# A change to a kernel

A Trainium2 kernel in raw Bass. Each change is traced through the code before it is run; then its result is given, and at the end why.

## The inputs

From the reference program:

~~~python
D_MODEL = 1024
BATCH = 1
SEQ = 256
DEPTH = 2
CHUNK = 64
EPS = 1e-6
GM_WIDTH = 1024
GM_GROUPS = 4
GM_BLOCK = 128
MLA_HEADS = 8
MLA_NOPE = 128
MLA_ROPE = 64
MLA_VDIM = 128
MLA_QK_DIM = MLA_NOPE + MLA_ROPE
MLA_Q_RANK = 384
MLA_KV_RANK = 256
MLA_WIDTH = MLA_HEADS * MLA_VDIM
ROPE_THETA = 10000.0
Q_BLOCK = 128
LRU_WIDTH = 1280
LRU_BLOCKS = 16
LRU_BW = LRU_WIDTH // LRU_BLOCKS
LRU_C = 8.0
CONV_W = 4
IN_SIZES = (GM_WIDTH, GM_WIDTH, GM_WIDTH, MLA_Q_RANK, MLA_KV_RANK, MLA_ROPE, MLA_WIDTH,
            LRU_WIDTH, LRU_WIDTH, D_MODEL, D_MODEL, D_MODEL)
N_IN = sum(IN_SIZES)
N_A = DEPTH // 2
N_B = DEPTH - N_A
POOL_WINDOWS = (2, 4, 8, 16)
POOL_GROUP = D_MODEL // len(POOL_WINDOWS)
N_HEADS = 16
HEAD_DIM = 64
N_KV_GROUPS = 4
HEADS_PER_GROUP = N_HEADS // N_KV_GROUPS
CMP_STRIDE = 16
CMP_LEN = 2 * CMP_STRIDE
CMP_HIDDEN = 128
SLC_BLOCK = 64
N_SELECT = 16
WINDOW = 512
Q_BLOCK_2 = 64
N_BRANCH = 3
ROPE_THETA_2 = 500000.0
ROT_DIM = HEAD_DIM // 4
D_FF = 2816
def setup_inputs(seed=0):
    out = dict(first_inputs(seed))
    for name, value in second_inputs(seed + 1).items():
        if name != "x":
            out[name + "_2"] = value
    return out
def setup_inputs(seed=0):
    import zlib
    import numpy as np
    out = dict(_drawn_inputs(seed))
    spreads = {}
    factors = {'gm_ln_g': 4.464,
     'gm_ln_b': 4.127,
     'gm_bs': 3.979,
     'mla_q_norm_g': 8.0,
     'mla_kv_norm_g': 8.0,
     'lru_b_a': 42.332,
     'lru_b_x': 24.612,
     'norm_kv_2': 8.0,
     'cmp_pos_k_2': 8.0,
     'cmp_pos_v_2': 4.129,
     'ffn_conv_b_2': 4.882,
     'norm_ple_2': 8.0}
    for name, (base, spread) in spreads.items():
        noise = np.random.default_rng([zlib.crc32(name.encode()), seed]).standard_normal(out[name].shape)
        drawn = base * np.exp(spread * noise) if base else spread * noise
        out[name] = __import__('jax').numpy.asarray(drawn.astype(out[name].dtype))
    for name, factor in factors.items():
        out[name] = (out[name] * factor).astype(out[name].dtype)
    return out
~~~

## The kernel

This version passes the check below. Parts that the changes do not touch are left out, as marked.

~~~python
import math
from collections import defaultdict
from contextlib import ExitStack
import numpy as np
import concourse.bass as bass
from concourse import mybir
F32 = mybir.dt.float32
F32R = mybir.dt.float32r
I32 = mybir.dt.int32
ACT = mybir.ActivationFunctionType
ALU = mybir.AluOpType
AX = mybir.AxisListType
P = 128
D = 1024
TOK = 256
TT = TOK // P
KT = D // P
# ... lines 18 to 24 left out
LT = LRU // P
# ... lines 26 to 38 left out
SW = 256
PIECE = 1024
RING = 6
SHIFT = 16
# ... lines 43 to 48 left out
ROW2 = {}
_at = 2 * P
for _name, _n in (("mix", L * KT), ("kv", KT), ("ffn", L * KT), ("ple", L * KT), ("posk", 16), ("posv", 16)):
    ROW2[_name] = _at
# ... lines 53 to 80 left out
SLOTS = STEPS = weight_slots()
PROJ_C = [(0, 2), (2, 4), (6, 4)]
DOWN = [(0, 2)] + [(2 + 4 * n, 4) for n in range(5)]
# ... lines 84 to 88 left out
def halves(k):
    return (0, (k + 1) // 2), ((k + 1) // 2, k)
# ... lines 91 to 144 left out
ROW = {}
# ... lines 146 to 164 left out
    def value(self, key, more=0):
        return self.n[key] + more
    def given(self, key, k=1):
        self.n[key] += k
        return k
    def taken(self, key, k=1):
        self.n[key] += k
        return self.n[key]
    def bank(self, ring, j=0):
        return (self.n[ring] + j) % 4 + (0 if ring == "J" else 4)
    def turn(self, ring, j=0):
        return (self.n[ring] + j) // 4 + 1
    def go(self, key, k):
        self.n[key] += k
def program(nc, slots, ins, out):
    ctx = ExitStack()
    with ctx:
# ... lines 182 to 191 left out
        def kb(n):
# ... lines 193 to 203 left out
        h_hi = sb("h_hi", [P, KT, TOK], F32R)
        h_lo = sb("h_lo", [P, KT, TOK], F32R)
        m = sb("m", [P, KT, TOK])
        w_hi = [sb(f"w_hi{b}", [P, PIECE + SHIFT], F32R) for b in range(RING)]
        landing = overlay([(f"raw{b}", [P, PIECE + SHIFT], F32) for b in range(RING)])
        raw = [landing[f"raw{b}"] for b in range(RING)]
        w_lo = [sb(f"w_lo{b}", [P, PIECE + SHIFT], F32R) for b in range(RING)]
        hf = sb("hf", [P, 2, TOK])
        o = overlay(
# ... lines 213 to 237 left out
            [kb(17), ("ident_r", [P, P], F32R), ("causal_r", [P, P], F32R), ("rtmp", [P, 2, TOK], F32),
             ("om", [P, 2, TT, 256], F32), ("otmp", [P, 2, 256], F32), ("Tc", [P, TT, NH, 16], F32)],
            [kb(28), ("q2", [P, KT, TOK], F32), ("kr2", [P, 4, TOK], F32), ("kz", [P, 2, 4, 2, TOK], F32),
             ("h2_hi", [P, KT, TOK], F32R), ("h2_lo", [P, KT, TOK], F32R), ("gtT", [P, TOK], F32), ("tcT", [P, NG, TOK], F32),
             kb(1), ("w1", [P, 2, 16, P], F32), ("cc", [P, 2 * NG + 1, TOK], F32), ("w2", [P, 2, P], F32), ("ge", [P, 4, 60], F32),
             ("ang", [P, 4, TOK], F32), ("vcz", [P, NG, 256], F32)],
            [kb(56), ("t1T", [P, 4, 4, P], F32), ("t0T", [P, 4, 2, P], F32)],
            [kb(78), ("T1", [P, 2, 4, 2, TOK], F32), ("T0", [P, 2, 4, 2, P], F32)],
            [kb(103), (None, [P, 496], F32), ("TcP", [P, TT, NH, 32], F32)],
        )
        ps = [ctx.enter_context(nc.psum_tensor(f"bank{b}", [P, 512], F32)) for b in range(8)]
        sems = {n: ctx.enter_context(nc.semaphore(n)) for n in (
            [f"raw_full{b}" for b in range(RING)] + ["hi_done", "w_split", "w_begun"]
            + [f"full{b}" for b in range(8)] + [f"free{b}" for b in range(8)]
            + ["const_in", "const_first", "x_in0", "x_in1", "post_in", "final_in", "rows_zero", "rows_in", "rows_first", "rows_pool", "par_ready", "x_part", "sq_part",
               "sq_bias", "root", "inverse", "xs_ready",
               "h_hi_done", "h_ready", "act_part", "dve_step", "act_step", "conv_ready", "cq_raw", "cq_f", "c_hi_done",
               "c_ready", "ms_c", "rstd_c", "kr_raw", "kr_ready", "qr_raw", "q_ready", "kv_ready", "gate_zero",
               "gate_in", "gate_used", "attn_dead", "s_ready", "p_exp", "p_ready", "pT_ready", "zb_ready", "y_f",
               "y_hi_done", "y_ready", "yc_f", "yc_hi_done", "yc_ready", "ln_sq", "ln_rstd", "m_hi_done", "v_ready", "ln_in", "ws_in", "wsT_ready", "vn_ready", "u_dead", "ln_part",
               "tanh_ready", "gates_ready", "sqrt_ask", "sqrt_done", "m_f", "m_ready", "gate_ready", "decay_part",
# ... lines 259 to 265 stand in the diff
        q, qr, kn, vm, kr, krz, xc, zc = o["q"], o["qr"], o["kn"], o["vm"], o["kr"], o["krz"], o["xc"], o["zc"]
        S1, S0, p0T, p1T, zb, yb_hi, yb_lo = (o[k] for k in ("S1", "S0", "p0T", "p1T", "zb", "yb_hi", "yb_lo"))
        vT, lng, lnb, uz, yc_hi, yc_lo = (o[k] for k in ("vT", "lng", "lnb", "uz", "yc_hi", "yc_lo"))
        rec = o["rec"]
# ... lines 270 to 277 left out
        y2_hi, y2_lo, ua, ug, sg = (o[k] for k in ("y2_hi", "y2_lo", "ua", "ug", "sg"))
# ... lines 279 to 288 left out
        def piece_of(slot, half):
            piece = 2 * slot + half
            k0, k1 = halves(SLOTS[slot][0])[half]
            return piece, piece % RING, (k1 - k0) * SLOTS[slot][1]
        def weights(t, slot, b, size=PIECE):
            first = place(slot) if b % 2 == 0 else SHIFT - place(slot)
            return t[b][:, first:first + size]
# ... lines 296 to 298 left out
        def _(sp):
            w = Walk(sp, "sp")
            def load(j, src):
# ... lines 302 to 304 left out
                for half, (k0, k1) in enumerate(halves(k)):
                    piece, b, size = piece_of(slot, half)
                    if piece >= RING:
                        sp.wait_ge(sems["w_begun"], piece - RING + 2)
                    sp.dma_start(weights(raw, slot, b, size).rearrange("p (k n) -> p k n", n=n), src[:, k0:k1, :])\
                        .then_inc(sems[f"raw_full{b}"], 16)
            def load_query(j, src):
                for half, (c0, c1) in enumerate(((0, NOPE), (NOPE, QKD))):
                    piece, b, size = piece_of(w.n["S"] + j, half)
                    sp.wait_ge(sems["w_begun"], piece - RING + 2)
# ... lines 315 to 325 left out
            for l in range(L):
# ... lines 327 to 349 left out
                def wide_square(label, t, c0):
                    for n in range(2):
                        for k in range(2):
                            load(k, rows_of(t, l, k * 4 * P, 4, c0 + n * 512, 512))
                        w.go("S", 2)
# ... lines 355 to 404 left out
            for t in range(TT):
                for half in range(2):
                    cols = slice(half * 512, (half + 1) * 512)
                    sp.wait_ge(sems["out_ready"], 2 * t + half + 1)
                    sp.dma_start(out[0, t * P:(t + 1) * P, cols], m_t[:, t, cols]).then_inc(sems["stored"], 16)
            sp.wait_ge(sems["stored"], 2 * 16 * TT)
        def layer_rows(l, name):
# ... lines 412 to 414 left out
            src = ins[key][l]
# ... lines 416 to 418 left out
        def credit(pool):
            pool.sem_inc(sems["b_used"], 1)
            pool.sem_inc(sems["f_ready"], 2)
            for b in range(8):
                pool.sem_inc(sems[f"free{b}"], 1)
        @block.gpsimd
        def _(pool):
# ... lines 426 to 438 left out
            def row(first, n, src):
                pool.dma_start(rows[first % P:first % P + n, first // P, :], src).then_inc(sems["rows_in"], 16)
# ... lines 441 to 455 left out
            for l in range(L):
# ... lines 457 to 461 left out
                for g, t in enumerate((ins["lru_w_a"], ins["lru_w_x"])):
                    for pair, r, rb, nr, cc, cb, ncol, b in gate_pieces():
                        src = t[bass.ds(l, 1), b:b + 9:8, rb:rb + nr, cb:cb + ncol].rearrange("a h i j -> i (a h) j")
                        pool.dma_start(wg[r:r + nr, g, :, pair, cc:cc + ncol], src).then_inc(sems["gate_in"], 16)
# ... lines 466 to 480 left out
            pool.dma_start(pool_a[:, :, :], ins["shape_constants"][:, NCONST:NCONST + 4 * 3 * P]
                           .rearrange("p (g n) -> p g n", g=4)).then_inc(sems["pool_in"], 16)
            pool.dma_start(scale_b[:, :], ins["pool_scale_2"].rearrange("l n -> (l n)").partition_broadcast(P))\
                .then_inc(sems["pool_in"], 16)
# ... lines 485 to 495 left out
            pool.memset(vcz[:, :, :], 0.0).then_inc(sems["nsa_zero"], w.given("nsa_zero"))
            pool.wait_ge(sems["nsa_zero"], w.value("nsa_zero"))
# ... lines 498 to 503 left out
        def _(pe):
            w = Walk(pe, "pe")
            def half_ready(slot, half):
                piece, b, _ = piece_of(slot, half)
                pe.wait_ge(sems["w_split"], piece + 1)
                return b
            def begun(mm):
                mm.then_inc(sems["w_begun"], w.given("w_begun"))
            def three(out_, lh, ll, rh, rl, start, stop, begins=False):
                first = pe.matmul(out_, lh, rh, start=start, stop=False)
                if begins:
                    begun(first)
                pe.matmul(out_, lh, rl, start=False, stop=False)
                return pe.matmul(out_, ll, rh, start=False, stop=stop)
            def plain(c0, width=P):
                return lambda t, k, n: t[:, k * n + c0:k * n + c0 + width]
            def features(j, job, cols, act, k0=0, start=True, stop=True, ready=None, tiles=KT,
# ... lines 521 to 524 left out
                banks = [w.bank("J", job + t) for t in range(len(cols))]
                if start:
                    for t, bank in enumerate(banks):
                        pe.wait_ge(free[bank], w.turn("J", job + t))
                parts = [(half, k, ka) for half, (ka, kb) in enumerate(halves(k_tiles)) if half in only
                         for k in range(ka, kb)]
                for half, k, ka in parts:
                    if k == ka:
                        b = half_ready(slot, half)
                    if ready:
                        pe.wait_ge(sems[ready], w.value(ready, k0 + k + 1 - tiles))
                    for t, col in enumerate(cols):
# ... lines 537 to 540 left out
                        if k == parts[-1][1] and stop:
                            mm.then_inc(sems[f"full{banks[t]}"], 1)
            def queries(j, job):
                slot = w.n["S"] + j
                for half, n in ((0, 2), (1, 1)):
                    banks = [w.bank("J", job + 2 * half + t) for t in range(n)]
                    for t, bank in enumerate(banks):
                        pe.wait_ge(free[bank], w.turn("J", job + 2 * half + t))
                    b = half_ready(slot, half)
                    for k in range(3):
                        for t, bank in enumerate(banks):
                            at = (k * n + t) * P
                            mm = three(acc(bank), weights(w_hi, slot, b)[:, at:at + P], weights(w_lo, slot, b)[:, at:at + P],
# ... lines 554 to 556 left out
            def tokens(j, job, act, k0=0, start=True, stop=True, ready=None, tiles=KT, only=(0, 1)):
                slot = w.n["S"] + j
                k_tiles, n = SLOTS[slot]
                banks = [w.bank("J", job + t) for t in range(TT)]
                if start and 0 in only:
                    for t, bank in enumerate(banks):
                        pe.wait_ge(free[bank], w.turn("J", job + t))
                for half in only:
                    ka, kb = halves(k_tiles)[half]
                    b = half_ready(slot, half)
                    for k in range(ka, kb):
                        if ready:
                            pe.wait_ge(sems[ready], w.value(ready, k0 + k + 1 - tiles))
                        for t in range(TT):
                            hi, lo = (a[:, k0 + k, t * P:(t + 1) * P] for a in act)
                            cols = slice((k - ka) * n, (k - ka + 1) * n)
                            mm = three(ps[banks[t]][:, 0:n], hi, lo, weights(w_hi, slot, b)[:, cols], weights(w_lo, slot, b)[:, cols],
# ... lines 574 to 585 stand in the diff
                            b = half_ready(slot, half)
                            first_piece = (j, half) == (parts[0][0], 0)
                            for k in range(ka, kb):
                                hi, lo = (a[:, k0 + k, t * P:(t + 1) * P] for a in act)
                                cols = slice((k - ka) * n, (k - ka + 1) * n)
                                mm = three(ps[bank][:, 0:n], hi, lo, weights(w_hi, slot, b)[:, cols], weights(w_lo, slot, b)[:, cols],
                                           k0 + k == 0, (j, k) == (parts[-1][0], k_tiles - 1),
                                           k == ka and first_piece == (t == 0))
                    mm.then_inc(sems[f"full{bank}"], 1)
            def wide_square(label, act, ready=None, in_turn=False):
                for n in range(2):
                    if n and in_turn:
                        tokens_in_turn([(0, 0), (1, 4)], 2, act)
                    else:
                        for k in range(2):
                            tokens(k, 2 * n, act, k0=4 * k, start=k == 0, stop=k == 1, ready=None if n else ready)
                    w.go("S", 2)
                w.go("J", 4)
            def side(j=0):
                b = w.bank("K", j)
                pe.wait_ge(free[b], w.turn("K", j))
                return b
# ... lines 608 to 614 stand in the diff
                        pe.wait_ge(free[b], w.turn("K", k % 4))
                    if src is not x and k % 4 == 0:
# ... lines 617 to 629 stand in the diff
                b = side()
                for n, src in enumerate(blocks):
                    mm = pe.transpose(ps[b][:, n * P:(n + 1) * P], src, c["ident"])
                filled(mm, b)
            def keys_values(j, job, act):
                slot = w.n["S"] + j
                bs_ = [half_ready(slot, half) for half in range(2)]
                hi, lo = ([weights(t, slot, b).rearrange("p (h n) -> p h n", h=4) for b in bs_] for t in (w_hi, w_lo))
                for t in range(4):
                    bank = w.bank("J", job + t)
                    pe.wait_ge(free[bank], w.turn("J", job + t))
                    for k in range(2):
                        mm = three(acc(bank), hi[k][:, t, 0:NOPE], lo[k][:, t, 0:NOPE],
                                   act[0][:, k, :], act[1][:, k, :], k == 0, k == 1)
                    mm.then_inc(sems[f"full{bank}"], 1)
                for t in range(TT):
                    bank = w.bank("J", job + 4 + t)
                    pe.wait_ge(free[bank], w.turn("J", job + 4 + t))
                    for k in range(2):
                        mm = three(ps[bank][:, :], act[0][:, k, t * P:(t + 1) * P], act[1][:, k, t * P:(t + 1) * P],
                                   hi[k][:, :, NOPE:2 * P], lo[k][:, :, NOPE:2 * P], k == 0, k == 1, t == TT - 1)
                    mm.then_inc(sems[f"full{bank}"], 1)
# ... lines 652 to 662 stand in the diff
                    w.go("S", 2), w.go("J", 4)
                    if l == i == 0:
                        pe.wait_ge(sems["rows_in"], 16 * (ROW_LOADS - len(LAYER_ROWS)))
                        for u in range(3):
# ... lines 667 to 672 left out
                for job, t0, n in ((6, 0, 3), (7, 3, 2)):
                    b = w.bank("J", job)
                    pe.wait_ge(free[b], w.turn("J", job))
# ... lines 676 to 681 left out
                for t in range(LT):
                    rep, o_ = t // 5, t % 5
                    near = [(n, i_) for n, (oo, i_) in enumerate(PAIRS) if oo == o_]
                    for g in range(2):
                        b = side()
# ... lines 687 to 791 left out
                for n in range(2):
                    for j, (k, tiles) in enumerate(PROJ_C):
                        if n == 1 and j == 2:
                            turn_merged(0)
                        tokens(j, 2 * n, (yc_hi, yc_lo), k0=k, start=j == 0, stop=j == 2,
                               ready=None if n else "yc_ready", tiles=LT)
# ... lines 798 to 812 left out
            def ple_product(l):
                pe.wait_ge(sems["p_ready2"], l + 1)
                bs_ = [half_ready(w.n["S"], half) for half in range(2)]
                for u, (n, t) in enumerate(QUARTERS):
                    bank = w.bank("J", u)
                    pe.wait_ge(free[bank], w.turn("J", u))
                    for k in range(2):
                        hi, lo = (a[:, 2 * l + k, t * P:(t + 1) * P] for a in (p_hi, p_lo))
                        cols = slice(n * 512, (n + 1) * 512)
# ... lines 822 to 830 left out
            def pooled(g):
# ... lines 832 to 834 left out
                for t in range(TT):
                    for k in range(2):
                        pe.wait_ge(sems["h_ready"], w.value("h_ready", 2 * g + k + 1 - KT))
                        slot = w.n["S"]
                        cols = slice((2 * (g % 2) + k) * SW, (2 * (g % 2) + k + 1) * SW)
                        tok = slice(t * P, (t + 1) * P)
                        mm = three(ps[bank][:, t * SW:(t + 1) * SW], h_hi[:, 2 * g + k, tok], h_lo[:, 2 * g + k, tok],
                                   weights(w_hi, slot, b)[:, cols], weights(w_lo, slot, b)[:, cols], k == 0, k == 1, g % 2 == 0 and t == 0 and k == 0)
# ... lines 843 to 846 left out
            pe.wait_ge(sems["pool_in"], 32)
            for u, (n, t) in enumerate(TOKEN_MAJOR):
# ... lines 849 to 852 left out
                for f in range(2):
                    g = 2 * n + f
                    o_ = ps[bank][:, f * SW:(f + 1) * SW]
                    for k in range(t + 1):
                        mm = pe.matmul(o_, pool_a[:, g, (t + k) * P:(t + k + 1) * P], pt[:, k, g * SW:(g + 1) * SW],
# ... lines 858 to 863 stand in the diff
                turn_x()
                for i in range(FT // 2):
                    features(0, 0, TWO, h, ready="h_ready")
                    features(1, 2, TWO, h)
                    w.go("S", 2), w.go("J", 4)
                w.go("f_ready", FT)
                for n in range(2):
                    for j, (k, tiles) in enumerate(DOWN[:4] if n else DOWN):
# ... lines 872 to 885 stand in the diff
                assert w.n["K"] == k0 + NSA_AT[name], name
                return side()
            def score_job(name):
                if name not in LATE_SCORES:
                    return job(name)
# ... lines 891 to 897 left out
            def emptied(name):
                if name in LATE_SCORES:
                    b = w.bank("J", LATE_SCORES[name])
                    pe.wait_ge(free[b], w.turn("J", LATE_SCORES[name]) + 1)
                    return
# ... lines 903 to 909 stand in the diff
            pe.wait_ge(sems["pos_set"], 2)
            pe.wait_ge(sems["cc_ready"], w.taken("cc_ready"))
            b = job("hidden")
            for n in range(2):
# ... lines 914 to 916 left out
            filled(mm, b)
            for u in range(2):
                b = job(f"keys{u}")
# ... lines 920 to 922 left out
                filled(mm, b)
            for j in (4, 5):
                tokens(j, 2 * j, h)
            w.go("S", 6), w.go("J", 12)
            h2 = (h2_hi, h2_lo)
            pe.wait_ge(sems["h2_ready"], KT)
# ... lines 929 to 932 left out
            b = job("kc")
# ... lines 934 to 990 left out
            def combine2(g):
                b = score_job(f"C{g}")
                pe.wait_ge(sems["o_ready"], 2 * g + 2)
# ... lines 994 to 1000 left out
            def project2(groups, order, turn=None):
                for g in groups:
                    pe.wait_ge(sems["o_split"], g + 1)
                    for half in range(2):
# ... lines 1005 to 1007 left out
                        for at, (n, t) in enumerate(order):
# ... lines 1009 to 1013 left out
                            cols = slice(n * 512, (n + 1) * 512)
# ... lines 1015 to 1031 left out
            pe.wait_ge(sems["masks_r"], 1)
# ... lines 1033 to 1052 left out
            pe.wait_ge(sems["tc_done"], 1)
# ... lines 1054 to 1077 left out
        def _(act):
            w = Walk(act, "act")
            def hi(j, half, ahead=2):
                slot = w.n["S"] + j + ahead
                if slot < len(SLOTS):
                    piece, b, size = piece_of(slot, half)
                    act.wait_ge(sems[f"raw_full{b}"], landed(piece))
                    act.copy(weights(w_hi, slot, b, size), weights(raw, slot, b, size)).then_inc(sems["hi_done"], 1)
# ... lines 1086 to 1112 left out
            def root(t):
                act.wait_ge(sems["sq_part"], w.value("sq_part"))
                act.wait_ge(sems["sq_bias"], w.taken("sq_bias"))
                act.activation(st[:, 6 + t:7 + t], st[:, 2 * t + 1:2 * t + 2], ACT.Sqrt, bias=st[:, 4 + t:5 + t],
                               scale=1.0 / D).then_inc(sems["root"], w.given("root"))
            def split_h(gain, keep=None):
                for k in range(KT):
                    b = w.bank("K", k % 4)
                    if k < 4:
                        act.wait_ge(full[b], w.turn("K", k))
                    else:
                        act.wait_ge(sems["h_ready"], w.value("h_ready", k - 3))
                    act.activation(h_hi[:, k, :], ps[b][:, (k // 4) * TOK:(k // 4 + 1) * TOK], ACT.Identity, scale=gain(k))\
                        .then_inc(sems["h_hi_done"], w.given("h_hi_done"))
                w.go("h_ready", KT)
                if keep:
                    keep()
                    act.wait_ge(sems["h_ready"], w.value("h_ready"))
                    for k in range(4):
                        act.activation(m[:, k:k + 5:4, :], ps[w.bank("K", k)][:, :].rearrange("p (a n) -> p a n", a=2),
                                       ACT.Identity).then_inc(free[w.bank("K", k)], 1)
# ... lines 1134 to 1139 stand in the diff
            act.wait_ge(sems["const_first"], 16)
            preload(ACT.Sqrt)
            for t in range(TT):
                act.wait_ge(sems[f"x_in{t}"], 16)
                for n in range(2):
                    square_x(n, t)
            hi(0, 0, ahead=0), hi(0, 1, ahead=0)
            w.go("K", 1)
            split_h(lambda k: vec(0, "pre", k))
            hi(1, 0, ahead=0), hi(1, 1, ahead=0)
# ... lines 1150 to 1159 left out
            for l in range(L):
                if l:
                    split_h(lambda k: vec(l, "pre", k))
                    hi(-1, 0), hi(-1, 1)
                for i in range(5):
# ... lines 1165 to 1169 left out
                    for n in range(2):
                        hi(0, n)
                        first_of("J", n, xc[:, dyn(i, 2, n), :], ACT.Identity,
                                 bias=par[:, bass.ds(l * P + (i * 2 + (ROW["cb"] + n)), 1)],
                                 scale=par[:, bass.ds(l * P + (i * 2 + (ROW["cw"] + 3 * LT + n)), 1)])
# ... lines 1175 to 1178 left out
                job = 0
                for j, nt in enumerate((2, 1, 2)):
                    for n in range(2):
                        hi(j, n)
                    for n in range(nt):
                        b = w.bank("J", job)
                        act.wait_ge(full[b], w.turn("J", job))
                        act.activation(m[:, job, :], acc(b), ACT.Square).then_inc(sems["cq_raw"], w.given("cq_raw"))
# ... lines 1187 to 1194 left out
                for t in range(LT):
# ... lines 1196 to 1211 left out
                    act.activation(R[:, t, :], R[:, t, :], ACT.Tanh,
                                          scale=decay[:, bass.ds(l, 1), t])\
# ... lines 1214 to 1370 left out
            def col(r, n=1):
                return par[:, bass.ds(r, n)]
# ... lines 1373 to 1385 left out
            def ffn(l):
# ... lines 1387 to 1392 left out
                for i in range(FT // 2):
                    for s, (dst, c0) in enumerate(((ua, 0), (ug, FT))):
                        for n in range(2):
# ... lines 1396 to 1398 left out
                            first_of("J", 2 * s + n, dst[:, n, :], ACT.Identity,
                                     bias=col(i * 2 + (conv_row(l, 3) + c0 + n)),
                                     scale=col(i * 2 + (conv_row(l, 2) + c0 + n)))
# ... lines 1402 to 1405 left out
                    for n in range(2):
                        act.wait_ge(sems["f_f"], w.taken("f_f"))
                        act.copy(y2_hi[:, dyn(i, 2, n), :], ua[:, n:n + 1, :])\
                            .then_inc(sems["f_hi_done"], w.given("f_hi_done"))
                    w.go("S", 2), w.go("J", 4)
                for n in range(2):
                    for j in range(5 if n else 6):
                        hi(j, 0), hi(j, 1)
                    if n == 0:
                        preload(ACT.Sqrt)
                    for t in range(1 if n else TT):
# ... lines 1417 to 1424 stand in the diff
                    hi(0, 0), hi(0, 1)
                    if n:
                        for t in range(TT):
                            square_part(0, t)
                    else:
                        hi(1, 0), hi(1, 1)
                    for t in range(TT):
                        if n == 0:
                            act.wait_ge(sems["inverse"], w.value("root", t - 1))
                        evac("J", 2 * n + t, G_t[:, t, n * 512:(n + 1) * 512], ACT.Sigmoid, width=512,
                             scale=st[:, 10 + t:11 + t])
# ... lines 1436 to 1445 left out
            k0 = w.n["K"]
            def at(name):
                return NSA_AT[name] - (w.n["K"] - k0)
# ... lines 1449 to 1452 left out
            act.copy(causal_r[:, :], c["causal1"][:, P:TOK]).then_inc(sems["masks_r"], 1)
# ... lines 1454 to 1457 left out
            for j in range(6):
# ... lines 1459 to 1463 left out
                for n in range(2):
# ... lines 1465 to 1467 left out
                    if j < 2:
                        for g_ in range(2):
                            src = ps[b][64 * g_:64 * g_ + 64, 0:TOK]
# ... lines 1471 to 1493 left out
            act.wait_ge(sems["nsa_zero"], 1)
# ... lines 1495 to 1505 left out
            def exps2(g):
                r = g % 2
                for i in range(6):
                    b = w.bank(*score_ring(f"S{g}.{i}"))
                    act.wait_ge(sems["t_max"], w.taken("t_max"))
                    for a in range(2 if i < 4 else 4):
                        if i < 4:
                            dst, src, e = T1[:, r, i, a, :], ps[b][:, a * TOK:(a + 1) * TOK], 8 + 2 * i + a
                        else:
                            dst, src, e = T0[:, r, 2 * (i - 4) + a // 2, a % 2, :], ps[b][:, a * P:(a + 1) * P], 4 * (i - 4) + a
# ... lines 1516 to 1536 left out
            act.wait_ge(sems["tc_ready"], 1)
            act.activation(Tc[:, :, :, :], Tc[:, :, :, :], ACT.Exp).then_inc(sems["tc_exp"], 1)
# ... lines 1539 to 1561 left out
        def _(dve):
            w = Walk(dve, "dve")
            def lo(j, half, ahead=2):
                slot = w.n["S"] + j + ahead
                if slot < len(SLOTS):
                    piece, b, size = piece_of(slot, half)
                    dve.wait_ge(sems["hi_done"], piece + 1)
                    dve.tensor_tensor(weights(w_lo, slot, b, size), weights(raw, slot, b, size), weights(w_hi, slot, b, size).bitcast(F32),
                                      ALU.subtract).then_inc(sems["w_split"], 1)
# ... lines 1571 to 1578 left out
            def scaled_x(t):
                inverse(t)
                for half in range(2):
                    cols = slice(half * 512, (half + 1) * 512)
                    dve.tensor_scalar(G_t[:, t, cols], x[:, t, cols], st[:, 8 + t:9 + t], None, ALU.mult)\
# ... lines 1584 to 1588 left out
            def low_h(gain, keep=False, between=None):
                for k in range(KT):
                    b = w.bank("K", k % 4)
                    if between and k == 4:
                        between()
                    dve.wait_ge(sems["h_hi_done"], w.taken("h_hi_done"))
                    dve.scalar_tensor_tensor(h_lo[:, k, :], ps[b][:, (k // 4) * TOK:(k // 4 + 1) * TOK], gain(k),
                                             h_hi[:, k, :].bitcast(F32), ALU.mult, ALU.subtract)\
                        .then_inc(sems["h_ready"], w.given("h_ready"))
                if not keep:
                    dve.wait_ge(sems["h_ready"], w.value("h_ready"))
# ... lines 1600 to 1605 stand in the diff
                dve.tensor_tensor(x[:, t, n * 512:(n + 1) * 512], x[:, t, n * 512:(n + 1) * 512], ps[b][:, :], ALU.add)\
                    .then_inc(free[b], 1)
            def dyn(i, k, n):
                return bass.ds(i * k + n, 1)
# ... lines 1610 to 1618 left out
            lo(0, 0, ahead=0)
            low_h(lambda k: vec(0, "pre", k), between=lambda: lo(0, 1, ahead=0))
            lo(1, 0, ahead=0), lo(1, 1, ahead=0)
# ... lines 1622 to 1674 left out
            for l in range(L):
# ... lines 1676 to 1802 left out
                def low_y(t, lo_part, hi_part):
                    dve.wait_ge(sems["y_hi_done"], w.taken("y_hi_done"))
                    dve.tensor_tensor(lo_part[:, t, :], hf[:, t % 2, :], hi_part[:, t, :].bitcast(F32),
                                             ALU.subtract).then_inc(sems["y_ready"], w.given("y_ready"))
# ... lines 1807 to 1910 left out
                def set_merged(n, t):
                    b = w.bank("J", t)
                    cols = slice(n * 512, (n + 1) * 512)
                    dve.wait_ge(full[b], w.turn("J", t))
                    dve.tensor_tensor(m_t[:, t, cols], G_t[:, t, cols], ps[b][:, :], ALU.mult).then_inc(free[b], 1)
                def add_merged(n, t, j=None):
                    j = t if j is None else j
                    b = w.bank("J", j)
                    cols = slice(n * 512, (n + 1) * 512)
                    both = hf[:, :, :].rearrange("p a n -> p (a n)")
                    dve.wait_ge(full[b], w.turn("J", j))
                    dve.tensor_tensor(both, G_t[:, t, cols], ps[b][:, :], ALU.mult).then_inc(free[b], 1)
                    dve.wait_ge(free[b], w.turn("J", j) + 1)
                    return dve.tensor_tensor(m_t[:, t, cols], m_t[:, t, cols], both, ALU.add)
                def low_merged(n):
                    for u in range(2):
# ... lines 1927 to 1933 left out
                        dve.sem_inc(sems["m_ready"], w.given("m_ready", 2))
# ... lines 1935 to 1977 left out
                def add_y(n, t):
                    b = w.bank("J", 2 * n + t)
                    dve.wait_ge(free[b], w.turn("J", 2 * n + t) + 1)
                    cols = slice(n * 512, (n + 1) * 512)
# ... lines 1982 to 2004 left out
            def col(r, n=1):
                return par[:, bass.ds(r, n)]
# ... lines 2007 to 2013 left out
            dve.wait_ge(sems["pool_in"], 32)
# ... lines 2015 to 2034 left out
            def ffn(l, finish):
# ... lines 2036 to 2041 left out
                for i in range(FT // 2):
                    for s, (u_, c0) in enumerate(((ua, 0), (ug, FT))):
                        for n in range(2):
                            lo(s, n)
                        for n in range(2):
                            dve.wait_ge(sems["act_part"], w.taken("act_part"))
                            b = w.bank("J", 2 * s + n)
                            for d in (1, 2):
                                ins_ = dve.scalar_tensor_tensor(u_[:, n, d:TOK], ps[b][:, 0:TOK - d],
                                                                col(i * 2 + (conv_row(l, 2 - d) + c0 + n)),
# ... lines 2052 to 2060 left out
                    for n in range(2):
                        dve.wait_ge(sems["f_hi_done"], w.taken("f_hi_done"))
                        t = dyn(i, 2, n)
                        dve.tensor_tensor(y2_lo[:, t, :], ua[:, n:n + 1, :], y2_hi[:, t, :].bitcast(F32),
                                                 ALU.subtract).then_inc(sems["f_ready"], w.given("f_ready"))
                    w.go("S", 2), w.go("J", 4)
                for n in range(2):
                    for j in range(5 if n else 6):
                        lo(j, 0), lo(j, 1)
                    if n:
                        biases()
# ... lines 2072 to 2082 stand in the diff
                    if n:
                        biases()
                    else:
                        lo(1, 0), lo(1, 1)
                        if l == 0:
                            position_terms()
                    for t in range(TT):
                        cols = slice(n * 512, (n + 1) * 512)
                        dve.wait_ge(free[w.bank("J", 2 * n + t)], w.turn("J", 2 * n + t) + 1)
                        dve.tensor_tensor(m_t[:, t, cols], G_t[:, t, cols], m_t[:, t, cols], ALU.mult)\
                            .then_inc(sems["dve_step"], w.given("dve_step"))
                        dve.wait_ge(sems["dve_step"], w.value("dve_step"))
                        dve.tensor_tensor(x[:, t, cols], x[:, t, cols], m_t[:, t, cols], ALU.add)\
# ... lines 2096 to 2101 left out
            def position_terms():
                dve.memset(cc[:, NG, :], 0.0).then_inc(sems["dve_step"], w.given("dve_step"))
                dve.wait_ge(sems["dve_step"], w.value("dve_step"))
                for n, key in enumerate(("posk", "posv")):
                    dve.tensor_copy(cc[:, NG, 32 * n:32 * n + 32:2], col(ROW2[key], 16)).then_inc(sems["pos_set"], 1)
# ... lines 2107 to 2131 left out
            rest, parts = 2 * math.pi, []
# ... lines 2133 to 2136 left out
            src = 0
            for part in parts:
# ... lines 2139 to 2141 left out
                src = 1
# ... lines 2143 to 2160 left out
            def low_h2(tiles):
                for t in tiles:
                    dve.wait_ge(sems["h_hi_done"], w.taken("h_hi_done"))
                    dve.scalar_tensor_tensor(h2_lo[:, t, :], m[:, t, :], col(ROW2["mix"] + KT + t),
                                             h2_hi[:, t, :].bitcast(F32), ALU.mult, ALU.subtract)\
                        .then_inc(sems["h2_ready"], w.given("h2_ready"))
# ... lines 2167 to 2233 left out
            def maxima(g, which=range(6)):
                r = g % 2
                for i in which:
# ... lines 2237 to 2239 left out
                    if i < 4:
                        dst, src = nm[:, r, 8 + 2 * i:10 + 2 * i], ps[b][:, :].rearrange("p (a k) -> p a k", a=2)
                    else:
                        dst, src = nm[:, r, 4 * (i - 4):4 * (i - 4) + 4], ps[b][:, :].rearrange("p (a k) -> p a k", a=4)
                    dve.tensor_reduce(dst, src, AX.X, ALU.max, negate=True).then_inc(sems["t_max"], w.given("t_max"))
# ... lines 2245 to 2259 left out
                    dve.tensor_copy(dst, ps[b][:, :]).then_inc(free[w.bank("K", at(f"X{g}.{n}"))], 1)
            def weigh2(g):
                r = g % 2
                for qt in (1, 0):
                    b = w.bank("K", at(f"V{g}.{qt}"))
                    dve.wait_ge(full[b], w.turn("K", at(f"V{g}.{qt}")))
                    dve.wait_ge(sems["o_ready"], w.value("o_ready"))
# ... lines 2267 to 2271 left out
                    dve.tensor_tensor(om[:, r, qt, :], otmp[:, 0, :], otmp[:, 1, :], ALU.add)\
                        .then_inc(sems["o_ready"], w.given("o_ready"))
            def low_o(g):
# ... lines 2275 to 2282 left out
                dve.sem_inc(sems["o_split"], 1)
# ... lines 2284 to 2305 left out
            dve.tensor_tensor(tc32, tc32, cm[:, :].unsqueeze(2).to_broadcast([P, 32, 16]), ALU.subtract)\
                .then_inc(sems["tc_ready"], 1)
            w.go("S", 4), w.go("J", 8)
            maxima(2, range(2))
            dve.wait_ge(sems["tc_exp"], 1)
# ... lines 2311 to 2316 left out
            dve.tensor_tensor(TcP[:, :, :, 0:16].rearrange("p t h k -> p (t h) k"), tc32,
                              cm[:, :].unsqueeze(2).to_broadcast([P, 32, 16]), ALU.mult).then_inc(sems["tc_done"], 1)
# ... lines 2319 to 2345 left out
            def final(t):
                dve.wait_ge(sems["final_in"], 16)
                inverse(t)
                for half in range(2):
                    cols = slice(half * 512, (half + 1) * 512)
# ... lines 2351 to 2354 left out
def kernel(**inputs):
# ... lines 2356 to 2361 left out
    for name in INPUTS:
        a = _np.ascontiguousarray(inputs[name])
        arrays[f"in_{name}"] = a
        ins[name] = nc.dram_tensor(f"in_{name}", a.shape, _mybir.dt.from_np(a.dtype), kind="ExternalInput").ap()
    a = shape_constants()
    arrays["in_shape_constants"] = a
    ins["shape_constants"] = nc.dram_tensor("in_shape_constants", a.shape, _mybir.dt.float32, kind="ExternalInput").ap()
# ... lines 2369 to 2372 left out
~~~

## The check

Each version is built for the chip and then run in the instruction-level simulator with its race detector on. The run must end, and the outputs must be finite and agree with the reference within bounds. A version can fail by a data race, a semaphore race, a deadlock, NaN or inf, wrong values, a read of memory that it has not written, or a refusal by the build. The simulator fills memory that was never written with NaN and refuses most reads of bytes that still belong to an earlier tile.

## Change 1, to the kernel above

~~~diff
--- before.py
+++ after.py
@@ -259,7 +259,7 @@
                "out_ready", "stored", "b_used"] + ["p_in_done", "pf_ready", "p_hi_done", "p_ready2", "nsa_in", "pos_ready", "sin_ready", "f_f", "f_hi_done", "f_ready",
                "sg_ready", "u_f", "u_hi_done", "u_ready", "hn_ready", "cc_ready", "hid_ready", "gelu_ask", "gelu_done",
                "ge_ready", "kc_ready", "vc_ready", "k2_ready", "q2_ready", "t_ready", "t_exp", "t_done", "o_hi_done",
-               "o_split", "final_ready", "nsa_zero", "masks_r", "h2_ready", "t_max", "tc_ready", "tc_exp", "tc_done", "o_ready", "pool_in", "pos_set"])}
+               "o_split", "final_ready", "nsa_zero", "masks_r", "h2_ready", "t_max", "tc_ready", "tc_exp", "tc_done", "o_ready", "pool_in", "pos_set", "xt_ready", "ht_hi", "ht_ready"])}
         full, free = ([sems[f"{k}{b}"] for b in range(8)] for k in ("full", "free"))
         c = {k: cst[:, a:b] for k, (a, b) in CONST.items()}
         R, I, cqv, c_hi, c_lo, wg = o["R"], o["I"], o["cqv"], o["c_hi"], o["c_lo"], o["wg"]
@@ -574,12 +574,14 @@
                                        start and k == 0, stop and k == k_tiles - 1, k == ka and t == 0)
                             if stop and k == k_tiles - 1:
                                 mm.then_inc(sems[f"full{banks[t]}"], 1)
-            def tokens_in_turn(parts, job, act):
+            def tokens_in_turn(parts, job, act, between=None):
                 for t in range(TT):
                     bank = w.bank("J", job + t)
                     if parts[0][1] == 0:
                         pe.wait_ge(free[bank], w.turn("J", job + t))
                     for j, k0 in parts:
+                        if between and (t, j) == (1, parts[1][0]):
+                            between()
                         slot = w.n["S"] + j
                         k_tiles, n = SLOTS[slot]
                         for half, (ka, kb) in enumerate(halves(k_tiles)):
@@ -608,7 +610,7 @@
             def filled(ins, b):
                 ins.then_inc(sems[f"full{b}"], 1)
                 w.go("K", 1)
-            def turn_token(t, src):
+            def turn_token(t, src, told=None):
                 for k in range(KT):
                     b = w.bank("K", k % 4)
                     if t == 0 and k < 4:
@@ -617,13 +619,23 @@
                         pe.wait_ge(sems["xs_ready"], w.taken("xs_ready"))
                     at = (k // 4) * TOK + t * P
                     mm = pe.transpose(ps[b][:, at:at + P], src[:, t, k * P:(k + 1) * P], c["ident"])
+                    if told:
+                        mm.then_inc(sems[told], w.given(told))
                     if t == TT - 1 and k >= 4:
                         mm.then_inc(sems[f"full{b}"], 1)
             def turned_all():
                 w.go("K", KT // 2)
                 w.go("h_ready", KT)
-            def turn_x():
+            def busy(b, n):
+                for _ in range(n):
+                    pe.transpose(ps[b][:, 0:P], c["ident"], c["ident"])
+            def turn_x(ahead=0, between=0):
                 for t in range(TT):
+                    n = between if t else ahead
+                    if n:
+                        b = w.bank("J", -4)
+                        pe.wait_ge(free[b], w.turn("J", -4) + 1)
+                        busy(b, n)
                     turn_token(t, G_t)
                 turned_all()
             def transposes(blocks):
@@ -652,11 +664,12 @@
             h = (h_hi, h_lo)
             TWO = [plain(0), plain(P)]
             pe.wait_ge(sems["const_first"], 16)
+            busy(0, 24)
             pe.wait_ge(sems["rows_first"], 16 * len(FIRST_ACT))
             pe.wait_ge(sems["rows_pool"], 16 * len(FIRST_POOL))
             transposes([rows[:, 0, :]])
             for l in range(L):
-                turn_x()
+                turn_x(between=16 if l else 0)
                 for i in range(5):
                     features(0, 0, TWO, h, ready="h_ready")
                     features(1, 2, TWO, h)
@@ -858,6 +871,35 @@
                                        start=k == 0, stop=k == t)
                 mm.then_inc(sems[f"full{bank}"], 1)
             w.go("J", 4)
+            def first_tile():
+                pe.wait_ge(free[w.bank("J", 2)], w.turn("J", 2) + 1)
+                turn_token(0, x, "xt_ready")
+            def gate_by_token():
+                at = w.n["ht_ready"]
+                banks = [w.bank("J", t) for t in range(TT)]
+                def piece(half, t):
+                    slot = w.n["S"]
+                    b = half_ready(slot, half)
+                    ka, kb = halves(SLOTS[slot][0])[half]
+                    if half == 0:
+                        pe.wait_ge(free[banks[t]], w.turn("J", t))
+                    for k in range(ka, kb):
+                        pe.wait_ge(sems["ht_ready"], at + KT * t + k + 1)
+                        tok, cols = slice(t * P, (t + 1) * P), slice((k - ka) * 512, (k - ka + 1) * 512)
+                        three(ps[banks[t]][:, :], h_hi[:, k, tok], h_lo[:, k, tok], weights(w_hi, slot, b)[:, cols],
+                              weights(w_lo, slot, b)[:, cols], k == 0, False, k == ka and (half == 0) == (t == 0))
+                piece(0, 0)
+                pe.wait_ge(free[w.bank("J", -1)], w.turn("J", -1) + 1)
+                turn_token(1, x)
+                w.go("K", KT // 2)
+                piece(1, 0)
+                piece(0, 1)
+                piece(1, 1)
+                w.go("ht_ready", 2 * KT)
+                tokens(1, 0, h, k0=4, start=False, ready="ht_ready")
+                w.go("S", 2)
+                tokens_in_turn([(0, 0), (1, 4)], 2, h)
+                w.go("S", 2), w.go("J", 4)
             def ffn(l):
                 if l:
                     ple_product(1)
@@ -872,14 +914,10 @@
                         tokens(j, 2 * n, (y2_hi, y2_lo), k0=k, start=j == 0, stop=j == 5,
                                ready=None if n else "f_ready", tiles=FT)
                     if n:
-                        tokens_in_turn([(4, DOWN[4][0]), (5, DOWN[5][0])], 2, (y2_hi, y2_lo))
+                        tokens_in_turn([(4, DOWN[4][0]), (5, DOWN[5][0])], 2, (y2_hi, y2_lo), first_tile)
                     w.go("S", 6)
                 w.go("J", 4)
-                for t in range(TT):
-                    pe.wait_ge(free[w.bank("J", t - 2)], w.turn("J", t - 2) + 1)
-                    turn_token(t, x)
-                turned_all()
-                wide_square("ple", h, "h_ready", in_turn=True)
+                gate_by_token()
             ffn(0)
             k0 = w.n["K"]
             def job(name):
@@ -903,7 +941,7 @@
                 n = k0 + NSA_AT[name]
                 pe.wait_ge(free[n % 4 + 4], n // 4 + 2)
             assert w.n["K"] == k0 + NSA_AT["norm0"]
-            turn_x()
+            turn_x(ahead=14)
             for j in range(4):
                 features(j, 2 * j, TWO, h, ready=None if j else "h_ready")
             pe.wait_ge(sems["nsa_in"], NSA_IN)
@@ -1134,6 +1172,18 @@
                     for k in range(4):
                         act.wait_ge(free[w.bank("K", k)], w.turn("K", k) + 1)
                 w.go("K", KT // 2)
+            def split_token(t, gain):
+                for k in range(KT):
+                    b = w.bank("K", k % 4)
+                    if t == 0:
+                        act.wait_ge(sems["xt_ready"], w.taken("xt_ready"))
+                    elif k < 4:
+                        act.wait_ge(full[b], w.turn("K", k))
+                    at = (k // 4) * TOK + t * P
+                    act.activation(h_hi[:, k, t * P:(t + 1) * P], ps[b][:, at:at + P], ACT.Identity, scale=gain(k))\
+                        .then_inc(sems["ht_hi"], w.given("ht_hi"))
+                if t:
+                    w.go("K", KT // 2)
             act.wait_ge(sems["rows_zero"], 1)
             for name, n in FIRST_ACT:
                 act.dma_start(rows[ROW[name]:ROW[name] + n, 0, :], layer_rows(0, name)).then_inc(sems["rows_first"], 16)
@@ -1417,8 +1467,10 @@
                         square_bank(n, t, 2 * n + t)
                     w.go("S", 6)
                 w.go("J", 4)
-                split_h(lambda k: col(ROW2["ple"] + l * KT + k))
-                hi(-1, 0), hi(-1, 1)
+                split_token(0, lambda k: col(ROW2["ple"] + l * KT + k))
+                hi(-1, 0)
+                split_token(1, lambda k: col(ROW2["ple"] + l * KT + k))
+                hi(-1, 1)
                 square_bank(1, 1, -1)
                 preload(ACT.Sigmoid)
                 for n in range(2):
@@ -1600,6 +1652,18 @@
                     for k in range(4):
                         dve.sem_inc(free[w.bank("K", k)], 1)
                 w.go("K", KT // 2)
+            def low_token(t, gain):
+                for k in range(KT):
+                    b = w.bank("K", k % 4)
+                    at, tok = (k // 4) * TOK + t * P, slice(t * P, (t + 1) * P)
+                    dve.wait_ge(sems["ht_hi"], w.taken("ht_hi"))
+                    dve.scalar_tensor_tensor(h_lo[:, k, tok], ps[b][:, at:at + P], gain(k), h_hi[:, k, tok].bitcast(F32),
+                                             ALU.mult, ALU.subtract).then_inc(sems["ht_ready"], w.given("ht_ready"))
+                if t:
+                    dve.wait_ge(sems["ht_ready"], w.value("ht_ready"))
+                    for k in range(4):
+                        dve.sem_inc(free[w.bank("K", k)], 1)
+                    w.go("K", KT // 2)
             def add_x_bank(n, t, u):
                 b = w.bank("J", u)
                 dve.wait_ge(full[b], w.turn("J", u))
@@ -2072,11 +2136,13 @@
                     for t in range(TT):
                         add_x_bank(n, t, 2 * n + t)
                         if (n, t) == (1, 0):
+                            low_token(0, lambda k: col(ROW2["ple"] + l * KT + k))
                             inverse(0, at=10)
                     w.go("S", 6)
                 w.go("J", 4)
-                low_h(lambda k: col(ROW2["ple"] + l * KT + k))
-                lo(-1, 0), lo(-1, 1)
+                lo(-1, 0)
+                low_token(1, lambda k: col(ROW2["ple"] + l * KT + k))
+                lo(-1, 1)
                 inverse(1, at=10)
                 for n in range(2):
                     lo(0, 0), lo(0, 1)
~~~

### Trace

1. The hunks in order.
- Semaphores: adds `xt_ready`, `ht_hi`, `ht_ready`.
- `tokens_in_turn`: a hook `between()` at `(t, j) == (1, parts[1][0])`.
- `turn_token`: with `told`, each transpose increments that semaphore. New `busy(b, n)` writes `ps[b][:, 0:P]`. `turn_x` gains `ahead` and `between`, on bank `w.bank("J", -4)`.
- PE start: `busy(0, 24)` on bank 0; `turn_x(between=16 if l else 0)`.
- New `first_tile` (token 0 transposes, told `xt_ready`) and `gate_by_token` (token 1 transposes, products into J banks).
- PE `ffn`: the hook is passed; the two-token loop, `turned_all` and `wide_square` go.
- `turn_x(ahead=14)` before the NSA part.
- ACT: `split_token` replaces `split_h` in `ffn`; reads K banks, writes `h_hi` per token.
- DVE: `low_token` replaces `low_h` in `ffn`; reads K banks, writes `h_lo` per token.

2. Semaphore space and increments. Three names are added against the 256 on the core, of which some are reserved. The printed lists hold about 6 + 3 + 16 + 130 names; one list line is cut, so the exact total cannot be formed. In `turn_token`, `told` is passed only with t = 0, and the `full` increment needs `t == TT - 1`, so no transpose carries two increments.

3. Layout of the K banks. TT = 2, KT = 8. Let K0..K3 be `w.bank("K", 0..3)`, among banks 4 to 7. For t = 0, `at = (k // 4) * TOK`:
- k = 0..3: banks K0..K3, columns 0:128, `xt_ready` reaches base + 1..4.
- k = 4..7: banks K0..K3 again, columns 256:384, `xt_ready` reaches base + 5..8.
For t = 1 the columns are 128:256 and 384:512. Each bank is 512 fp32 columns, one 2 KiB bank, and every transpose covers all 128 partitions.

4. How the old code kept engines apart on a bank. `split_h` waits `act.wait_ge(full[b], w.turn("K", k))` for k < 4, which fires after the last transpose into that bank. For k ≥ 4 it waits `act.wait_ge(sems["h_ready"], w.value("h_ready", k - 3))`, so ACT returns to bank k % 4 only after DVE's read for k − 4 has completed. DVE follows ACT through `h_hi_done`.

5. ACT against PE, token 0. `split_token(0)` waits `w.taken("xt_ready")`, which is base + k + 1. At k = 0 ACT reads `ps[K0][:, 0:128]` once transpose 0 has completed. Does anything hold transpose 4, which writes `ps[K0][:, 256:384]`? In `turn_token` the `free[b]` wait is under `t == 0 and k < 4`, and the `xs_ready` wait is under `src is not x`, while `src` is `x` here. So transposes 4 to 7 carry no wait. ACT's read of K0 is neither before nor after PE's write k = 4. The same holds for k = 1..3 against k = 5..7. The columns are disjoint but bank and quadrants are shared. The Trainium skill, "PSUM — Partial Sum Buffer", states that two engines on one bank and quadrant collide even at disjoint columns, and that the guard must be by bank rather than address. This is an unordered pair on both calls of `ffn`.

6. Could an earlier ACT wait order it after transpose 7 by another path? Before `split_token(0)` ACT runs `square_bank(n, t, 2 * n + t)` for n = 1 with `range(1 if n else TT)`, so only (1, 0), on J bank 2. PE fills that bank at the end of t = 0 of `tokens_in_turn`, before `first_tile`. The `hi(j, …)` calls wait on DMA landings, which follow `w_begun`. With `ahead=2`, `hi(4, 1)` is piece 2·(S+6)+1 = 2S+13, whose load waits `w_begun ≥ 2S+13−6+2 = 2S+9`, the begin of piece 2S+8, (j = 4, half 0), given at t = 0. That also precedes `first_tile`. The body of `square_bank` is left out. No printed wait puts ACT behind transpose 7.

7. ACT against DVE on one bank. `low_token` k reads `ps[K(k%4)]` after `ht_hi ≥ k + 1`. `split_token` at k = 4 waits only on `xt_ready` for t = 0, and on nothing for t = 1, since `elif k < 4` has no else. DVE's read of K0 columns 0:128 (k = 0) and ACT's read of K0 columns 256:384 (k = 4) are unordered. The same page counts a ScalarE read against a VectorE read as a collision. The wait on `h_ready` at `k - 3` that closed this pair went out with `split_h`.

8. PE token 1 transposes against token 0 readers. `piece(0, 0)` uses `halves(4)[0] = (0, 2)` and waits `ht_ready ≥ at + 1` and `at + 2`. Then `turn_token(1, x)` writes K0..K3 with no bank wait at t = 1. The line before it waits `free[w.bank("J", -1)]` at turn + 1, given by `add_x_bank(1, 1, 3)`. DVE issues that after `low_token(0)`, with `inverse(0, at=10)` between, whose body is left out. That increment is on a DVE compute instruction behind all of `low_token(0)`'s, so it covers all eight reads. This later pair is likely ordered.

9. Deadlock check. PE's `first_tile` waits J bank 2 freed by `add_x_bank(1, 0, 2)`, which precedes `low_token(0)` on DVE. ACT's `split_token(0)` needs only `xt_ready`. PE then runs j = 5 for t = 1, whose pieces were split already for t = 0. DVE goes `low_token(0)`, `add_x_bank(1, 1)`, `lo(-1, 0)`. After `w.go("S", 6)`, `lo(-1, 0)` is slot S+1, half 0. `piece(0,0)` and `piece(1,0)` use slot S, split by `hi(4, ·)` and `lo(4, ·)`. `hi(-1, 0)` is piece 2S+2 in the new numbering and needs `w_begun ≥ 2S−2`, the begin of piece 2S−3, (j = 4, half 1), given at t = 1 before the hook. `hi(-1, 1)` needs the begin of (5, half 0), given just after the hook. Both arrive without a cycle.

10. Counts. `w_begun`: `(half == 0) == (t == 0)` gives one begin in `piece(0,0)` and one in `piece(1,1)`, two per slot, the second after both tokens' use has started. `ht_ready`: 16 per `ffn`; `tokens(1, 0, h, k0=4, ready="ht_ready")` waits value + 4 + k + 1 − 8 = at + 13..16, token 1's tiles 4..7, as needed. `h_ready` loses 8 steps on PE, ACT and DVE alike, and `h_hi_done` on ACT and DVE. `K` advances by 4 on each engine.

11. `busy`. `busy(0, 24)` follows `const_first`, which loads `ident`; bank 0 has no reader until its `full` fires. In `turn_x` the wait `free[b] ≥ w.turn("J", -4) + 1` puts the writes after the bank's last release, and the next user of that bank is a PE group with `start`. Which reader gives that release is in lines left out.

12. Weighing. The build has no visible ground for refusal and step 9 finds no cycle. Steps 5 and 7 are unordered on every schedule and are met in `ffn(0)`, step 5 first; step 8 ranks below them. A pass would need the detector to track PSUM by bytes only, since the columns are disjoint. The forecast is a PSUM bank conflict on the K banks, reported as a data race.

Verdict before the run: it fails with a data race (chance of passing: 12 in 100).

### Result

The version failed with a data race.

~~~text
PsumBankConflict: PSUM bank conflict (core 0): Activation READ(bank6) and the earlier PE WRITE(bank6) both use PSUM bank 6, partitions 0-31, and nothing orders them: the earlier instruction is PE instruction #6216 and engine Activation is only synchronized with PE instructions through #6212.
Prior Instruction I-8467 :  PE Matmult out=[dt.float32@bank6_set+256:[[512, 128], [1, 128]]] in=[dt.float32@cst_set:[[1733, 128], [1, 128]], dt.float32@x_set+512:[[2048, 128], [1, 128]]] start_tensor_calc=True stop_tensor_calc=True is_transpose=True tile_size=(128, 128) tile_position=(0, 0)  update:S[xt_ready]++1
Current Instruction I-13382 : ACT Activation wait:S[xt_ready]>=1 out=[dt.float32r@h_hi_set:[[2048, 128], [1, 128]]] in=[dt.float32@bank6_set:[[512, 128], [1, 128]], 0, dt.float32@par_set+296:[[896, 128], [1, 1]], 0] func=ActivationFunctionType.Identity  update:S[ht_hi]++1
~~~

## Trying a fix

Step 5 found it. I-8467, PE's k = 4 transpose (x offset 512) into bank6 at +256, has no wait, while ACT's `xt_ready` ≥ 1 covers only #6212, k = 0, not #6216. The patch also closes step 7's `ht_ready` gap and adds a wait for step 8's pair in `gate_by_token`.

~~~diff
--- before.py
+++ after.py
@@ -891,4 +891,5 @@
                 piece(0, 0)
                 pe.wait_ge(free[w.bank("J", -1)], w.turn("J", -1) + 1)
+                pe.wait_ge(sems["ht_ready"], at + KT)
                 turn_token(1, x)
                 w.go("K", KT // 2)
@@ -1176,11 +1177,14 @@
                 for k in range(KT):
                     b = w.bank("K", k % 4)
-                    if t == 0:
-                        act.wait_ge(sems["xt_ready"], w.taken("xt_ready"))
-                    elif k < 4:
+                    if k >= 4:
+                        act.wait_ge(sems["ht_ready"], w.value("ht_ready", k - 3))
+                    elif t:
                         act.wait_ge(full[b], w.turn("K", k))
+                    elif k == 0:
+                        act.wait_ge(sems["xt_ready"], w.taken("xt_ready", KT))
                     at = (k // 4) * TOK + t * P
                     act.activation(h_hi[:, k, t * P:(t + 1) * P], ps[b][:, at:at + P], ACT.Identity, scale=gain(k))\
                         .then_inc(sems["ht_hi"], w.given("ht_hi"))
+                w.go("ht_ready", KT)
                 if t:
                     w.go("K", KT // 2)
~~~

ACT starts token 0 after all eight transposes, returns to a bank only after DVE's read of k − 4, and PE starts token 1 after all eight DVE reads. ACT's `ht_ready` count advances 8 per token, 16 per `ffn`, as on PE and DVE. No cycle appears: `low_token(0)` precedes `add_x_bank(1, 1, 3)` and needs only `ht_hi`. The risk left is in `busy` and in the cut bodies of `square_bank` and `inverse`. Chance of passing: 83 in 100.

The patched version passed the check.

The pass bears out step 5's pair, now closed: the patch cures it and keeps the split by token. Waiting for all eight counts orders more than needed: k = 0 to 3 would need counts 5 to 8, so ACT's first reads no longer overlap the last transposes. The `ht_ready` waits for steps 7 and 8 were not tested alone; step 8's may be redundant. The patched version was not run on a chip.

## Why change 1 failed

The rule, from the Trainium skill, "PSUM — Partial Sum Buffer", and enforced in the message: two engines on one bank and quadrant must be ordered, even at disjoint columns.

Before the change `split_h` kept it with `full[b]`, given by the bank's last write, and `h_ready` at k − 3.

A chip is exposed too: the skill page reports status 1004 and wrong read data when such accesses overlap; on a chip this version is not run.

The trace in hindsight. The forecast was right, and step 5 decided it.

Step 2 is false: "6 + 3 + 16 + 130 names; one list line is cut". The list is printed whole: 6 + 3 + 16 + 113 = 138.

The result settles step 6 (the left-out `square_bank` gave ACT no order behind the reported transpose) and step 12's doubt about byte-only tracking. The pairs of steps 7 and 8 were not reported; the patched version has an explicit wait for each. Step 11 rested on left-out lines ("loads `ident`", "no reader until its `full` fires"); the patched version leaves `busy` as it was and passed.

To carry over. When a PSUM reader's wait moves from a per-bank signal to a per-instruction one, list every later PE write and every other engine's access, read or write, in that same bank and quadrant, at any columns, and find the wait that orders each against the read.
